# A change to a kernel

A Trainium2 kernel in raw Bass. Each change is traced through the code before it is run; then its result is given, and at the end why.

## The inputs

From the reference program:

~~~python
D_MODEL = 2048
BATCH = 1
SEQ = 256
DEPTH = 1
D_MIX = D_MODEL
SB_HEAD_DIM = 64
SB_WIDTH = D_MIX // 4
SB_HEADS = SB_WIDTH // SB_HEAD_DIM
SSM_WIDTH = D_MIX // 4
SSM_GROUP_CH = 16
SSM_GROUPS = SSM_WIDTH // SSM_GROUP_CH
SSM_STATE = 64
DIFF_WIDTH = D_MIX - SB_WIDTH - SSM_WIDTH
DIFF_HEAD_DIM = 64
DIFF_V_DIM = 2 * DIFF_HEAD_DIM
DIFF_HEADS = DIFF_WIDTH // DIFF_V_DIM
IN_COLS = 3 * SB_WIDTH + SSM_WIDTH + 3 * DIFF_WIDTH
N_GROUPS = 4
EXPERTS_PER_GROUP = 8
N_EXPERTS = N_GROUPS * EXPERTS_PER_GROUP
TOP_K_IN_GROUP = 2
D_EXPERT = D_MODEL // 4
Q_BLOCK = 128
EPS = 1e-6
kernel_name = 'hybrid_sb_s5_diffattn_hmoe'
~~~

The reference program's inputs, by name, type and shape:

~~~text
x: float32 [1, 256, 2048]
norm_mix_g: float32 [1, 2048]
w_in: float32 [1, 2048, 5120]
sb_norm_g: float32 [1, 512]
ssm_lam_re: float32 [1, 32, 64]
ssm_lam_im: float32 [1, 32, 64]
ssm_b_re: float32 [1, 32, 64, 16]
ssm_b_im: float32 [1, 32, 64, 16]
ssm_c_re: float32 [1, 32, 16, 64]
ssm_c_im: float32 [1, 32, 16, 64]
ssm_d: float32 [1, 32, 16]
ssm_log_dt: float32 [1, 32]
ssm_w_glu: float32 [1, 512, 512]
ssm_b_glu: float32 [1, 512]
ssm_norm_g: float32 [1, 512]
diff_lq1: float32 [1, 64]
diff_lk1: float32 [1, 64]
diff_lq2: float32 [1, 64]
diff_lk2: float32 [1, 64]
diff_subln_g: float32 [1, 128]
w_out: float32 [1, 2048, 2048]
norm_ffn_g: float32 [1, 2048]
router_group_w: float32 [1, 2048, 4]
router_group_b: float32 [1, 4]
router_expert_w: float32 [1, 4, 2048, 8]
router_expert_b: float32 [1, 4, 8]
expert_w1: float32 [1, 32, 2048, 512]
expert_w3: float32 [1, 32, 2048, 512]
expert_w2: float32 [1, 32, 512, 2048]
final_norm_g: float32 [2048]
~~~

## The kernel

This version passes the check below. Parts that the changes do not touch are left out, as marked.

~~~python
import concourse.bass as bass
from concourse import mybir
from contextlib import ExitStack
import math
D = 2048
T = 256
P = 128
TB = T // P
DC = D // P
SBW = D // 4
SBH = SBW // 64
SSW = D // 4
SG, SN, SC = SSW // 16, 64, 16
ST = SG * SN // P
DFH = (D - SBW - SSW) // 128
IN_COLS = 3 * SBW + SSW + 3 * (D - SBW - SSW)
NG, EPG = 4, 8
NE = NG * EPG
DE = D // 4
EC = DE // P
EPS = 1e-6
LAM_INIT = 0.8 - 0.6 * math.exp(-0.3 * 0)
QSCALE = 64 ** -0.5
NEG = -1e30
UW = 4096
SLOTS_A = 4
SLOTS_B = 6
SLOT = 64
QE = P // SLOT
ITERS = NE // QE
PASSES = T // SLOT
EXTRA = 8
BLOCKS = ([("u", 0, 3 * SBW)] + [("sbq", 0, 0), ("sbk", 0, SBW), ("sbv", 0, 2 * SBW)]
          + [(k, i, 3 * SBW + SSW + o * (D - SBW - SSW) + 512 * i)
             for i in range(2) for o, k in enumerate(("dfq", "dfk", "dfv"))])
NB = len(BLOCKS)
OUT_UNITS = [(0, 0), (1, 0), (0, 1), (1, 1), (2, 0), (2, 1), (3, 0), (3, 1)]
UNITS_A = 2 * NB + len(OUT_UNITS)
def build(nc, x, norm_mix_g, w_in, sb_norm_g, lam_re, lam_im, b_re, b_im, c_re, c_im, ssm_d, log_dt,
          w_glu, b_glu, ssm_norm_g, lq1, lk1, lq2, lk2, subln_g, w_out, norm_ffn_g,
          rg_w, rg_b, re_w, re_b, e_w1, e_w3, e_w2, final_g, out):
    F = mybir.dt.float32
    BF = mybir.dt.bfloat16
    I32 = mybir.dt.int32
    ALU = mybir.AluOpType
    ACT = mybir.ActivationFunctionType
    AX = mybir.AxisListType.X
    ds = bass.ds
    ctx = ExitStack()
    with ctx:
        def sb(name, shape, dt=F):
            return ctx.enter_context(nc.sbuf_tensor(name, shape, dt))
        def sem(name):
            return ctx.enter_context(nc.semaphore(name))
# ... lines 55 to 59 left out
        reg_s = sb("reg_s", [P, 4096])
        reg_d = sb("reg_d", [P, 8192])
        def slot(s):
            return ring4[:, s * UW:(s + 1) * UW] if s < SLOTS_A else reg_e[:, (s - SLOTS_A) * UW:(s - SLOTS_A + 1) * UW]
        def slot_of(j):
            return (j + SLOTS_A) % SLOTS_B
        def used(n_, k):
            return n_ * 6 + SLOTS_B + k
        def unit(s):
            return slot(s).rearrange("p (c n) -> p c n", n=512)
        def unit2(s):
            return slot(s).rearrange("p (c n) -> p c n", n=D)
        def v3(ap, b):
            return ap.rearrange("p (a b) -> p a b", b=b)
        xt = v3(reg_x[:, :], D)
        xnT = v3(reg_t[:, :], T)
# ... lines 76 to 125 left out
        g_mix, g_ffn = pcol[:, 0:16], pcol[:, 16:32]
# ... lines 127 to 137 left out
        rmsc = sb("rmsc", [P, 16])
# ... lines 139 to 141 left out
        psb = [ctx.enter_context(nc.psum_tensor(f"ps{i}", [P, 512], F)) for i in range(8)]
        pj, at = psb[0:4], psb[4:8]
# ... lines 144 to 160 left out
        vchain = sem("vchain")
        achain = sem("achain")
# ... lines 163 to 165 left out
        tr_done = sem("tr_done")
        tr_evac = sem("tr_evac")
# ... lines 168 to 214 left out
        lam_exp = sem("lam_exp")
        h_add = sem("h_add")
        h_sq = sem("h_sq")
        h_rs = sem("h_rs")
        hn_s = sem("hn_s")
        h_hi = sem("h_hi")
        h_r1 = sem("h_r1")
        h_mid = sem("h_mid")
        h_lo = sem("h_lo")
        rt_done = sem("rt_done")
        rt_sel = sem("rt_sel")
        rt_m = sem("rt_m")
        rt_e = sem("rt_e")
        rk_done = sem("rk_done")
        rk_ready = sem("rk_ready")
        e_sel = sem("e_sel")
        e_selw = sem("e_selw")
        e_gath = sem("e_gath")
        e_gev = sem("e_gev")
# ... lines 234 to 238 left out
        e_silu = sem("e_silu")
        e_h = sem("e_h")
# ... lines 241 to 248 left out
        hi = reg_y[:, 0:2048].bitcast(BF).rearrange("p (b d) -> p b d", d=D)
        mid = reg_y[:, 2048:4096].bitcast(BF).rearrange("p (b d) -> p b d", d=D)
        lo = reg_s[:, 0:2048].bitcast(BF).rearrange("p (b d) -> p b d", d=D)
# ... lines 252 to 269 left out
        r_gm, r_m1, r_m2, r_mx, r_gs, r_dn, r_w1, r_w2 = (r_(2 * i, 1) for i in range(8))
        r_tp, r_el, r_e1, r_e2, r_s8, r_g8, r_t8 = (r_(16 + 16 * i, EPG) for i in range(7))
        r_goh, r_xg, r_ex, r_desc = r_(128, NG), r_(136, 5), r_(146, 5), rtmp[:, 156:164]
        r_big = rtmp[:, 164:228].rearrange("p (b k e) -> p b k e", b=2, e=EPG)
        xeT = v3(reg_t[:, 0:2048], P)
        a1 = reg_t[:, 2048:2560]
        a3 = reg_t[:, 2560:3072]
        hs = reg_t[:, 3072:3328]
        hT = v3(reg_t[:, 3328:3584], SLOT)
        gT = reg_t[:, 3584:3840]
        selS = reg_t[:, 3840:3968].bitcast(BF).rearrange("p (b q s) -> p b q s", b=2, q=QE)
        selW = reg_s[:, 3840:4096].rearrange("p (b q s) -> p b q s", b=2, q=QE)
        hn = v3(reg_d[:, 0:4096], D)
        hr1 = v3(reg_d[:, 4096:8192], D)
        ye = reg_d[:, 4096:6144]
        fg = reg_d[:, 0:2048]
        junk = (reg_d[:, 2048:4096], reg_d[:, 6144:8192])
        fin = dfc[:, 0, 0:8]
        w_in_u = w_in.rearrange("l (c p) n -> p (l c) n", p=P)
        w_out_u = w_out.rearrange("l (c p) n -> p (l c) n", p=P)
        x_v = x.rearrange("o (b p) d -> p (o b) d", p=P)
        out_v = out.rearrange("o (b p) d -> p (o b) d", p=P)
        w1_v = e_w1.rearrange("l e (h c p) n -> p (l e) h c n", h=2, p=P)
        w3_v = e_w3.rearrange("l e (h c p) n -> p (l e) h c n", h=2, p=P)
        w2_v = e_w2.rearrange("l e (h c p) n -> p (l e) h c n", h=2, p=P)
        @block.sync
        def _(sp):
            for b in range(TB):
                sp.dma_start(xt[:, b, :], x_v[:, b, :]).then_inc(x_in[b], 16)
            sp.dma_start(spar[:, 0, :], lam_re.rearrange("l (j h) n -> (l j) (h n)", h=2)).then_inc(lam_in, 16)
            sp.dma_start(spar[:, 1, :], lam_im.rearrange("l (j h) n -> (l j) (h n)", h=2)).then_inc(lam_in, 16)
# ... lines 301 to 307 left out
            def later_parameters():
# ... lines 309 to 314 left out
                for k in range(NG):
                    sp.dma_start(rw[:, :, NG + EPG * k:NG + EPG * (k + 1)],
                                 re_w[:, k].rearrange("l (c p) e -> p (l c) e", p=P)).then_inc(rw_in, 16)
                sp.dma_start(rw[:, :, 0:NG], rg_w.rearrange("l (c p) e -> p (l c) e", p=P)).then_inc(rw_in, 16)
                sp.dma_start(rbias[:, 0:NG], rg_b.broadcast_to([P, NG])).then_inc(rw_in, 16)
                sp.dma_start(rbias[:, NG:], re_b.rearrange("l g e -> l (g e)").broadcast_to([P, NE])).then_inc(rw_in, 16)
            for n in range(UNITS_A):
                s = n % SLOTS_A
# ... lines 323 to 333 left out
                if n == 12:
                    sp.wait_ge(bu_done, ST)
                    for b in range(TB):
                        sp.dma_start(xt[:, b, :], x_v[:, b, :]).then_inc(x2_in, 16)
            def item(n_, e):
                for k in range(6):
                    s = slot_of(k)
                    sp.wait_ge(slot_free, n_ * 6 + k + 1)
                    w = (w1_v, w3_v, w2_v)[k // 2]
                    src = w[:, ds(e, 1), k % 2, :, :]
                    sp.dma_start(unit(s) if k < 4 else unit2(s), src.rearrange("p e c n -> p (e c) n")).then_inc(ring_in[s], 16)
# ... lines 345 to 351 left out
            for k in range(2 * TB):
                sp.wait_ge(f_out, k + 1)
                w = slice(D // 2 * (k % 2), D // 2 * (k % 2) + D // 2)
                sp.dma_start(out_v[:, k // 2, w], xt[:, k // 2, w]).then_inc(f_st, 16)
            sp.wait_ge(f_st, 16 * 2 * TB)
        @block.gpsimd
        def _(g):
            n = [0]
            def link(ins):
                n[0] += 1
                ins.then_inc(gchain, 1)
                g.wait_ge(gchain, n[0])
            G = nc.gpsimd
# ... lines 365 to 372 left out
            def pick(t, pattern, base, cm, op, fill):
                return G.affine_select(out=t, in_=t, compare_op=op, fill=fill, base=base, pattern=pattern,
                                       channel_multiplier=cm)
# ... lines 376 to 396 left out
            def rot_in(j):
                g.wait_ge(s_prod, j + 1)
                if j >= 2:
                    g.wait_ge(s_scan, j - 1)
                ab, v = s_ab[j % 2], s_v[j % 2]
                G.tensor_tensor(v[:, 0, :], ab[:, 0, 0, :], ab[:, 1, 1, :], ALU.subtract)
                G.tensor_tensor(v[:, 1, :], ab[:, 0, 1, :], ab[:, 1, 0, :], ALU.add).then_inc(s_rot, 1)
            def rot_out(j):
                g.wait_ge(s_out, j + 1)
                if j >= 2:
                    g.wait_ge(sy_used, j - 1)
                df, s = s_df[j % 2], s_s[j % 2]
                G.tensor_tensor(s[:, 0, :], df[:, 0, 0, :], df[:, 1, 1, :], ALU.add).then_inc(s_state, 1)
# ... lines 410 to 414 left out
            for j in range(ST + 1):
                if j < ST:
                    rot_in(j)
                if j >= 1:
                    rot_out(j - 1)
            g.wait_ge(sy_used, ST)
            g.wait_ge(s_state, ST)
            link(G.memset(dk[64:128, :, 0, :], 0.0))
            G.memset(dk[0:64, :, 1, :], 0.0).then_inc(dk_zero, 1)
            for b in range(TB):
                g.wait_ge(h_hi, b + 1)
                G.tensor_tensor(hr1[:, b, :], hn[:, b, :], hi[:, b, :], ALU.subtract).then_inc(h_r1, 1)
            for b in range(TB):
                g.wait_ge(h_mid, b + 1)
                G.tensor_tensor(lo[:, b, :], hr1[:, b, :], mid[:, b, :], ALU.subtract).then_inc(h_lo, 1)
        @block.scalar
        def _(a):
            A = nc.scalar
            cp = ACT.Copy
            a.wait_ge(x_in[0], 16)
            A.activation(xn[:, 0, :], xt[:, 0, :], ACT.Square, accum_out=rmsc[:, 0:1]).then_inc(xsum, 1)
            a.wait_ge(rstd_s, 1)
            A.activation(rmsc[:, 4:6], rmsc[:, 2:4], ACT.Sqrt).then_inc(achain, 1)
            a.wait_ge(rstd_s, 2)
            A.activation(xn[:, 0, :], xt[:, 0, :], cp, scale=rmsc[:, 6:7]).then_inc(xnorm, 1)
            a.wait_ge(pT_evac, 1)
            for n_ in range(DC // 2):
                a.wait_ge(tr_done, n_ + 1)
                for k in range(2):
                    c = 2 * n_ + k
                    last = A.activation(xnT[:, c, :], pj[n_ % 4][:, k * T:(k + 1) * T], cp, scale=g_mix[:, c:c + 1])
                last.then_inc(tr_evac, 1)
            def evac(n_):
                kind, i, _c = BLOCKS[n_]
# ... lines 449 to 492 left out
            a.wait_ge(nsum, 1)
            A.activation(rstd_t, at[2][:, 0:T], ACT.Sqrt, scale=1.0 / SSW, bias=lam_s[:, 6:7]).then_inc(nrt, 1)
            for hp in range(SBH // 2):
                a.wait_ge(z_done, hp + 1)
# ... lines 497 to 499 left out
                if hp == 0:
                    a.wait_ge(nrt, 1)
                A.activation(sp_e[:, :, :], sp_a[:, :, :], ACT.Exp, scale=-1.0).then_inc(z_abs, 2)
                a.wait_ge(z_abs, 6 * hp + 4)
                A.activation(sp_a[:, :, :], sp_e[:, :, :], ACT.Ln, bias=1.0).then_inc(z_abs, 2)
# ... lines 505 to 510 left out
                a.wait_ge(sbo_done, hp + 1)
                A.activation(yT[:, hp, :], at[2][:, 0:T], cp).then_inc(sbo_evac, 1)
            a.wait_ge(ny, 1)
            a.wait_ge(sbo_evac, SBH // 2)
            A.activation(nrm_sq[:, :, :], yT[:, 0:4, :], ACT.Square).then_inc(nsq, 1)
            a.wait_ge(nsum, 2)
            A.activation(rstd_t, at[3][:, 0:T], ACT.Sqrt, scale=1.0 / SBW, bias=lam_s[:, 6:7]).then_inc(nrt, 1)
            a.wait_ge(lam_sum, 1)
            A.activation(lam_s[:, 2:4], lam_s[:, 0:2], ACT.Exp).then_inc(lam_exp, 1)
            a.wait_ge(dk_zero, 2)
            a.wait_ge(glu_y, 1)
            for n_ in (5, 6):
                evac(n_)
            def df_exp(h):
                a.wait_ge(d_max, h + 1)
                nm, su = dfc[:, h % 2, 0:4], dfc[:, h % 2, 4:8]
                if h:
                    a.wait_ge(d_a, h)
                for r in range(2):
                    A.activation(df_p0[:, r * P:(r + 1) * P], at[0][:, r * P:(r + 1) * P], ACT.Exp,
                                 bias=nm[:, r:r + 1], accum_out=su[:, r:r + 1])
                for r in range(2):
                    last = A.activation(df_p1[:, r * T:(r + 1) * T], at[1][:, r * T:(r + 1) * T], ACT.Exp,
                                        bias=nm[:, 2 + r:3 + r], accum_out=su[:, 2 + r:3 + r])
                last.then_inc(d_exp, 1)
            def df_copy(h):
                a.wait_ge(d_pv, h + 1)
                A.activation(yT[:, 8 + h, :], at[3][:, (h % 2) * T:(h % 2) * T + T], cp).then_inc(d_y, 1)
            def df_squares(k):
                a.wait_ge(d_y, 4 * k + 4)
                A.activation(v3(df_sq, T), yT[:, 8 + 4 * k:12 + 4 * k, :], ACT.Square).then_inc(nsq, 1)
            def df_roots(k):
                a.wait_ge(nsum, 3 + k)
                a.wait_ge(ny, 2 + k)
                for i in range(2):
                    last = A.activation(df_rt[:, 512 * i:512 * i + 512], at[i][:, :], ACT.Sqrt, scale=1.0 / P, bias=lam_s[:, 6:7])
                last.then_inc(nrt, 1)
# ... lines 548 to 559 left out
            def h_squares(k):
                a.wait_ge(h_add, TB * (k + 1))
                w = slice(512 * k, 512 * k + 512)
                for b in range(TB):
                    last = A.activation(hr1[:, b, w], xt[:, b, w], ACT.Square, accum_out=fin[:, 4 * b + k:4 * b + k + 1])
                last.then_inc(h_sq, 1)
            def h_evac(n_):
                a.wait_ge(tr_done, DC // 2 + n_ + 1)
                for k in range(2):
                    c = 2 * n_ + k
                    last = A.activation(xnT[:, c, :], at[2 + n_ % 2][:, k * T:(k + 1) * T], cp, scale=g_ffn[:, c:c + 1])
                last.then_inc(tr_evac, 1)
            for k in range(4):
                h_squares(k)
                h_evac(2 * k)
                if k == 3:
                    a.wait_ge(h_rs, 1)
                    A.activation(rmsc[:, 4:6], rmsc[:, 2:4], ACT.Sqrt).then_inc(achain, 1)
                h_evac(2 * k + 1)
            a.wait_ge(h_rs, 2)
            for b in range(TB):
                A.activation(hn[:, b, :], xt[:, b, :], cp, scale=rmsc[:, 10 + b:11 + b]).then_inc(hn_s, 1)
                a.wait_ge(hn_s, b + 1)
                A.activation(hi[:, b, :], hn[:, b, :], cp).then_inc(h_hi, 1)
            for b in range(TB):
                a.wait_ge(h_r1, b + 1)
                A.activation(mid[:, b, :], hr1[:, b, :], cp).then_inc(h_mid, 1)
                if b == 0:
                    a.wait_ge(rt_m, 1)
                    A.activation(r_ex, r_xg, ACT.Exp).then_inc(rt_e, 1)
            a.dma_start(fg, final_g.unsqueeze(0).broadcast_to([P, D])).then_inc(fg_in, 16)
            def a_items(i_, n0, nq):
                for q in range(nq):
                    n_ = n0 + q
                    a.wait_ge(slot_free, used(n_, 2))
                    a.wait_ge(e_hT, n_ + 1)
                    A.activation(a1, psb[0][:, :], cp).then_inc(e_a1, 1)
                    a.wait_ge(e_hT, n_ + 2)
                    a.wait_ge(e_h, n_ + 1)
                    A.activation(hs, psb[2][:, 0:256], ACT.Silu).then_inc(e_silu, 1)
                    a.wait_ge(slot_free, used(n_, 6))
                    a.wait_ge(e_comb, i_ * 8 + 1)
                    for b in range(2):
                        last = A.activation(ye[64 * q:64 * q + 64, 512 * b:512 * b + 512], psb[3][64 * b:64 * b + 64, :], cp)
                    last.then_inc(e_yev, 1)
# ... lines 605 to 611 left out
            for b in range(TB):
# ... lines 613 to 617 left out
                a.wait_ge(f_rs, 2 * b + 1)
                A.activation(rmsc[:, 4 + b:5 + b], rmsc[:, 2 + b:3 + b], ACT.Sqrt).then_inc(f_sq, 1)
        @block.vector
        def _(v):
            V = nc.vector
            n = [0]
            def link(ins):
                n[0] += 1
                ins.then_inc(vchain, 1)
                v.wait_ge(vchain, n[0])
            MAGIC = 1.5 * 2.0 ** 23
# ... lines 629 to 643 left out
            V.scalar_tensor_tensor(xn[:, 1, :], xt[:, 1, :], 1.0, xt[:, 1, :], ALU.mult, ALU.mult,
                                   accum_out=rmsc[:, 1:2]).then_inc(xsum, 1)
            v.wait_ge(xsum, TB)
            V.tensor_scalar(rmsc[:, 2:4], rmsc[:, 0:2], 1.0 / D, EPS, ALU.mult, ALU.add).then_inc(rstd_s, 1)
            v.wait_ge(achain, 1)
            V.reciprocal(rmsc[:, 6:8], rmsc[:, 4:6]).then_inc(rstd_s, 1)
            v.wait_ge(rstd_s, 2)
            V.tensor_scalar(xn[:, 1, :], xt[:, 1, :], rmsc[:, 7:8], None, ALU.mult).then_inc(xnorm, 1)
            v.wait_ge(pT_done, 1)
            V.tensor_copy(pcol[:, 0:49], at[0][:, 0:49]).then_inc(pT_evac, 1)
# ... lines 654 to 659 left out
            R = lambda i: sw[:, i, :]
# ... lines 661 to 738 left out
            def ph_b(k, j):
                return ph[:, k, j, :].unsqueeze(1).broadcast_to([P, 2, T])
            def s_products(j):
                v.wait_ge(bu_done, j + 1)
                if j >= 2:
                    v.wait_ge(s_rot, j - 1)
                bu = v3(at[j % 2][:, :], T)
                V.tensor_tensor(s_ab[j % 2][:, 0, :, :], bu, ph_b(0, j), ALU.mult)
                V.tensor_tensor(s_ab[j % 2][:, 1, :, :], bu, ph_b(1, j), ALU.mult).then_inc(s_prod, 1)
            def s_scans(j):
# ... lines 749 to 763 left out
                df = s_df[j % 2]
                V.tensor_tensor(s_s[j % 2][:, 1, :], df[:, 0, 1, :], df[:, 1, 0, :], ALU.subtract).then_inc(s_im, 1)
            def s_skip(q):
                v.wait_ge(sy_used, 4 * q + 4)
                V.scalar_tensor_tensor(uT[:, q, :], uT[:, q, :], d_sk[:, q:q + 1], at[2 + q % 2][:, 0:T],
                                       ALU.mult, ALU.add).then_inc(sy_evac, 1)
# ... lines 770 to 781 left out
            def norm_four(n_, first, gain):
                v.wait_ge(nrt, n_)
                link(V.reciprocal(rstd_t, rstd_t))
                for q in range(4):
                    last = V.scalar_tensor_tensor(yT[:, first + q, :], yT[:, first + q, :], gain[:, q:q + 1], rstd_t,
                                                  ALU.mult, ALU.mult)
                last.then_inc(ny, 1)
# ... lines 789 to 806 left out
            def df_max(h):
                v.wait_ge(d_sc, h + 1)
                if h >= 2:
                    v.wait_ge(d_a, h - 1)
                mx = dfc[:, h % 2, 8:12]
                V.reduce_max(mx[:, 0:2], at[0][:, 0:2 * P].rearrange("p (r k) -> p r k", r=2), axis=AX)
                link(V.reduce_max(mx[:, 2:4], at[1][:, :].rearrange("p (r k) -> p r k", r=2), axis=AX))
                V.tensor_scalar(dfc[:, h % 2, 0:4], mx, -1.0, None, ALU.mult).then_inc(d_max, 1)
            def df_diff(h):
                v.wait_ge(d_exp, h + 1)
# ... lines 817 to 824 left out
                V.scalar_tensor_tensor(df_a[:, P:3 * P], df_p1[:, 0:T], ri[:, 2:3], df_t[:, P:3 * P],
                                       ALU.mult, ALU.subtract).then_inc(d_a, 1)
                v.wait_ge(d_tr, h + 1)
                if h:
# ... lines 829 to 835 left out
                    link(V.reciprocal(df_rt, df_rt))
                    y4 = yT[:, 5 + h:9 + h, :]
                    V.scalar_tensor_tensor(y4, y4, g_df, v3(df_rt, T), ALU.mult, ALU.mult).then_inc(ny, 1)
            v.wait_ge(x2_in, 16 * TB)
            for k in range(4):
                v.wait_ge(*((unit_used, 2 * NB + 3), (unit_used, 2 * NB + 4), (slot_free, 4), (slot_free, 6))[k])
                for b in range(TB):
                    w = slice(512 * k, 512 * k + 512)
                    V.tensor_tensor(xt[:, b, w], pj[2 * (k % 2) + b][:, :], xt[:, b, w], ALU.add).then_inc(h_add, 1)
            v.wait_ge(h_sq, 4)
            link(V.reduce_sum(rmsc[:, 8:10], v3(fin, 4), axis=AX))
            V.tensor_scalar(rmsc[:, 2:4], rmsc[:, 8:10], 1.0 / D, EPS, ALU.mult, ALU.add).then_inc(h_rs, 1)
            link(V.tensor_scalar(r_desc, iota_s[:, 0:EPG], -1.0, float(EPG), ALU.mult, ALU.add))
            v.wait_ge(achain, 2)
            V.reciprocal(rmsc[:, 10:12], rmsc[:, 4:6]).then_inc(h_rs, 1)
            v.wait_ge(h_rs, 2)
            v.wait_ge(rt_done, 1)
            v.wait_ge(rw_in, 16 * 7)
            for b in range(TB):
                last = V.scalar_tensor_tensor(lg[:, b, :], at[0][:, 36 * b:36 * b + 36], rmsc[:, 10 + b:11 + b], rbias[:, :],
                                              ALU.mult, ALU.add)
            link(last)
            def along(ap, w):
                return ap.broadcast_to([P, TB, w])
            def first_hit(dst, src, mx, w):
                link(V.reduce_max(mx, src, axis=AX))
                link(V.tensor_tensor(r_tp[:, :, 0:w], src, along(mx, w), ALU.is_ge))
                link(V.tensor_tensor(r_tp[:, :, 0:w], r_tp[:, :, 0:w], r_desc[:, 0:w].unsqueeze(1).broadcast_to([P, TB, w]), ALU.mult))
                link(V.reduce_max(r_mx, r_tp[:, :, 0:w], axis=AX))
                link(V.tensor_tensor(dst, r_tp[:, :, 0:w], along(r_mx, w), ALU.is_equal))
            o4 = [P, TB, NG, EPG]
            g4 = r_goh.unsqueeze(3).broadcast_to(o4)
            def by_group(ap):
                return ap.unsqueeze(2).broadcast_to(o4)
            first_hit(r_goh, lg[:, :, 0:NG], r_gm, NG)
            V.tensor_tensor(r_xg[:, :, 0:NG], lg[:, :, 0:NG], along(r_gm, NG), ALU.subtract)
            link(V.tensor_tensor(r_big, lg[:, :, NG:].rearrange("p b (k e) -> p b k e", e=EPG), g4, ALU.mult))
            link(V.reduce_sum(r_el, r_big.rearrange("p b k e -> p b e k"), axis=AX))
            first_hit(r_e1, r_el, r_m1, EPG)
            link(V.scalar_tensor_tensor(r_el, r_e1, NEG, r_el, ALU.mult, ALU.add))
            first_hit(r_e2, r_el, r_m2, EPG)
            V.tensor_tensor(r_xg[:, :, NG:NG + 1], r_m2, r_m1, ALU.subtract).then_inc(rt_m, 1)
            link(V.tensor_tensor(r_s8, r_e1, r_e2, ALU.add))
            sel4, gat4, selb4 = (t.rearrange("p b (k e) -> p b k e", e=EPG) for t in (sel, gat, selb))
            V.tensor_tensor(selb4, by_group(r_s8), g4, ALU.mult).then_inc(rt_sel, 1)
            V.tensor_tensor(sel4, by_group(r_s8), g4, ALU.mult)
            v.wait_ge(rt_e, 1)
            ex2 = r_ex[:, :, NG:NG + 1]
            link(V.reduce_sum(r_gs, r_ex[:, :, 0:NG], axis=AX))
            link(V.scalar_tensor_tensor(r_dn, ex2, 1.0, r_gs, ALU.add, ALU.mult))
            link(V.reciprocal(r_w1, r_dn))
            link(V.tensor_tensor(r_w2, r_w1, ex2, ALU.mult))
            V.tensor_tensor(r_g8, r_e1, along(r_w1, EPG), ALU.mult)
            link(V.tensor_tensor(r_t8, r_e2, along(r_w2, EPG), ALU.mult))
            link(V.tensor_tensor(r_g8, r_g8, r_t8, ALU.add))
            link(V.tensor_tensor(gat4, by_group(r_g8), g4, ALU.mult))
            v.wait_ge(rk_done, 1)
            rk = at[1][:, 0:2 * NE].rearrange("p (b e) -> p b e", e=NE)
            V.tensor_copy(x_cnt, at[2][:, 0:NE])
            link(V.scalar_tensor_tensor(pos, rk, 1.0, sel[:, :, :], ALU.add, ALU.mult))
            V.tensor_scalar(pos, pos, 1.0, None, ALU.subtract).then_inc(rk_ready, 1)
            v.wait_ge(rk_ready, 1)
            def extra_items():
                link(V.tensor_scalar(x_n, x_cnt, float(SLOT), None, ALU.is_gt))
                for k in range(2, PASSES):
                    link(V.scalar_tensor_tensor(x_n, x_cnt, float(SLOT * k), x_n, ALU.is_gt, ALU.add))
                link(V.tensor_tensor_scan(x_e, ones[:, 0:NE], x_n, 0.0, ALU.mult, ALU.add))
                link(V.tensor_tensor(x_c, x_e, x_n, ALU.subtract))
                V.tensor_copy(n_extra, x_e[:, NE - 1:NE])
                o8, o9 = [P, EXTRA, NE], [P, TB, EXTRA, NE]
                c8, e8 = x_c.unsqueeze(1).broadcast_to(o8), x_e.unsqueeze(1).broadcast_to(o8)
                i8 = iota_s[:, 0:EXTRA].unsqueeze(2).broadcast_to(o8)
                V.tensor_tensor(x_in_e, i8, c8, ALU.is_ge)
                link(V.tensor_tensor(x_t[:, 1], i8, e8, ALU.is_lt))
                link(V.tensor_tensor(x_in_e, x_in_e, x_t[:, 1], ALU.mult))
                link(V.tensor_tensor(x_t[:, 0], x_in_e, iota_s[:, 0:NE].unsqueeze(1).broadcast_to(o8), ALU.mult))
                link(V.reduce_sum(x_id, x_t[:, 0], axis=AX))
                V.tensor_copy(ids, x_id)
                link(V.tensor_scalar(x_c, x_c, 1.0, float(SLOT), ALU.subtract, ALU.mult))
                link(V.tensor_tensor(x_q[:, :, :], pos, x_c.unsqueeze(1).broadcast_to([P, TB, NE]), ALU.add))
                x9 = x_in_e.unsqueeze(1).broadcast_to(o9)
                link(V.tensor_tensor(x_t, x9, x_q.unsqueeze(2).broadcast_to(o9), ALU.mult))
                link(V.reduce_sum(posx[:, :, NE:], x_t, axis=AX))
                V.scalar_tensor_tensor(posx[:, :, NE:], iota_s[:, 0:EXTRA].unsqueeze(1).broadcast_to([P, TB, EXTRA]), -float(SLOT),
                                       posx[:, :, NE:], ALU.mult, ALU.add)
                link(V.tensor_tensor(x_t, x9, gat.unsqueeze(2).broadcast_to(o9), ALU.mult))
                V.reduce_sum(gatx[:, :, NE:], x_t, axis=AX).then_inc(rk_ready, 1)
                v.wait_ge(rk_ready, 2)
            v.sem_inc(e_h, 1)
            gfb = g_ffn.unsqueeze(2).broadcast_to([P, DC, P])
            def select(i_, n0, nq):
                ob3 = [P, nq, SLOT]
                for b in range(TB):
                    at_s = posx[:, b, ds(n0, nq)].unsqueeze(2).broadcast_to(ob3)
                    last = V.tensor_tensor(selS[:, b, 0:nq, :], at_s, iota_s[:, :].unsqueeze(1).broadcast_to(ob3), ALU.is_equal)
                last.then_inc(e_sel, 1)
                v.wait_ge(e_sel, i_ + 1)
                for b in range(TB):
                    w = gatx[:, b, ds(n0, nq)].unsqueeze(2).broadcast_to(ob3)
                    last = V.tensor_tensor(selW[:, b, 0:nq, :], selS[:, b, 0:nq, :], w, ALU.mult)
                last.then_inc(e_selw, 1)
            select(0, 0, QE)
            def v_items(i_, n0, nq, first=False):
                ns = nq * SLOT
                for k in range(4):
                    v.wait_ge(e_gath, i_ * 4 + k + 1)
                    V.tensor_tensor(xeT[:, 4 * k:4 * k + 4, 0:ns], v3(psb[4 + k % 2][:, :], P)[:, :, 0:ns],
                                    gfb[:, 4 * k:4 * k + 4, 0:ns], ALU.mult).then_inc(e_gev, 1)
                v.wait_ge(e_gt, i_ + 1)
                V.tensor_copy(gT[0:ns, :], psb[6][0:ns, 0:256]).then_inc(e_gtev, 1)
                for q in range(nq):
                    n_ = n0 + q
                    v.wait_ge(slot_free, used(n_, 4))
                    v.wait_ge(e_hT, n_ + 1)
                    V.tensor_copy(a3, psb[1][:, :]).then_inc(e_a3, 1)
                    if q == 0:
                        if first:
                            extra_items()
                        select(i_ + 1, n0 + nq, nq)
                    v.wait_ge(e_silu, n_ + 1)
                    V.tensor_tensor(hT[:, :, :], v3(psb[2][:, 256:512], SLOT), v3(hs, SLOT), ALU.mult).then_inc(e_h, 1)
                    v.wait_ge(slot_free, used(n_, 6))
                    v.wait_ge(e_comb, i_ * 8 + 1)
                    for b in range(2):
                        last = V.tensor_copy(ye[64 * q:64 * q + 64, 1024 + 512 * b:1536 + 512 * b],
                                             psb[4][64 * b:64 * b + 64, :])
                    last.then_inc(e_yev, 1)
                for k in range(8):
                    b, c = k // 4, k % 4
                    v.wait_ge(e_comb, i_ * 8 + k + 2)
                    w = slice(512 * c, 512 * c + 512)
                    V.tensor_tensor(xt[:, b, w], psb[6 + k % 2][:, :], xt[:, b, w], ALU.add).then_inc(e_acc, 1)
            v_items(0, 0, QE, first=True)
            with v.Fori(1, ITERS) as it:
# ... lines 970 to 977 left out
            for b in range(TB):
                v.wait_ge(f_sq, 2 * b + 1)
                link(V.reduce_sum(rmsc[:, 12 + b:13 + b], fin[:, 4 * b:4 * b + 4], axis=AX))
                V.tensor_scalar(rmsc[:, 2 + b:3 + b], rmsc[:, 12 + b:13 + b], 1.0 / D, EPS, ALU.mult, ALU.add).then_inc(f_rs, 1)
                v.wait_ge(f_sq, 2 * b + 2)
                V.reciprocal(rmsc[:, 6 + b:7 + b], rmsc[:, 4 + b:5 + b]).then_inc(f_rs, 1)
                v.wait_ge(f_rs, 2 * b + 2)
                for k in range(2):
                    w = slice(D // 2 * k, D // 2 * k + D // 2)
                    V.scalar_tensor_tensor(xt[:, b, w], xt[:, b, w], rmsc[:, 6 + b:7 + b], fg[:, w], ALU.mult, ALU.mult).then_inc(f_out, 1)
        @block.tensor
        def _(pe):
            M = nc.tensor.matmul
            TR = nc.tensor.transpose
            pe.wait_ge(cst, 1)
            for m in range(DC // 2):
                if m == 0:
                    pe.wait_ge(xnorm, TB)
                if m >= 4:
                    pe.wait_ge(tr_evac, m - 3)
                for k2 in range(2):
                    for b in range(TB):
                        c = 2 * m + k2
                        last = TR(pj[m % 4][:, k2 * T + b * P:k2 * T + b * P + P], xn[:, b, c * P:(c + 1) * P], ident[:, :])
                last.then_inc(tr_done, 1)
                if m == 1:
                    pe.wait_ge(par_in, 16 * 7)
# ... lines 1005 to 1013 left out
            def b_transpose(n_):
                if n_ == 0:
                    pe.wait_ge(b_in, 16 * 4)
                if n_ >= 2:
                    pe.wait_ge(bT_evac, n_ - 1)
                k, q = n_ // 4, n_ % 4
                TR(at[2 + n_ % 2][:, 0:P], bnat[:, k, 4 * q:4 * q + 4, :].rearrange("p a c -> p (a c)"), ident[:, :]).then_inc(bT_done, 1)
            def c_transpose(k):
                if k == 0:
                    pe.wait_ge(c_in, 16 * 4)
                    pe.wait_ge(pT_evac, 1)
                    pe.wait_ge(sp_read, 1)
                for q in range(4):
                    last = TR(at[k][:, P * q:P * q + P], (cnat, cnat2)[k][:, q, :, :].rearrange("p d n -> p (d n)"), ident[:, :])
                last.then_inc(cT_done, 1)
            def wait_unit(n_):
                pe.wait_ge(ring_in[n_ % SLOTS_A], 16 * (n_ // SLOTS_A + 1))
            def project(n_, half, ct):
# ... lines 1032 to 1034 left out
                if ct == 0:
# ... lines 1036 to 1038 left out
                    if half == 0 and n_ < 2:
                        pe.wait_ge(tr_evac, DC // 2)
                bank = pj[2 * (n_ % 2) + (ct if kind in ("sbv", "dfv") else ct // 2)]
                for c in range(8):
# ... lines 1043 to 1050 left out
            def s_in(j):
                if j == 0:
                    pe.wait_ge(bT_evac, 8)
                    pe.wait_ge(pj_evac, 1)
                    pe.wait_ge(c_ready, 2)
                if j >= 2:
                    pe.wait_ge(s_prod, j - 1)
                for k in range(2):
                    last = M(at[j % 2][:, k * T:(k + 1) * T], bpad[:, k, j, :], uT[:, j // 4, :], start=True, stop=True)
                last.then_inc(bu_done, 1)
            def s_y(j):
                pe.wait_ge(s_state, j + 1)
                pe.wait_ge(s_im, j + 1)
                q, i = j // 4, j % 4
                if q >= 2 and i == 0:
                    pe.wait_ge(sy_evac, q - 1)
                o = at[2 + q % 2][32 * i:32 * i + 32, 0:T]
                M(o, crT[:, 0, j, :], s_s[j % 2][:, 0, :], start=True, stop=False)
                last = M(o, crT[:, 1, j, :], s_s[j % 2][:, 1, :], start=False, stop=True)
                last.then_inc(sy_used, 1)
# ... lines 1071 to 1087 left out
            def glu():
                pe.wait_ge(glu_in, 16)
                pe.wait_ge(gelu_s, 4)
                for co in range(4):
                    for c in range(4):
                        last = M(at[co // 2][:, (co % 2) * T:(co % 2) * T + T], glu_w[:, c, co * P:(co + 1) * P], uT[:, c, :],
                                 start=c == 0, stop=c == 3)
                    last.then_inc(glu_done, 1)
            def sums4(n_, bank):
                pe.wait_ge(nsq, n_)
                for q in range(4):
                    last = M(bank[:, 0:T], ones[:, :], nrm_sq[:, q, :], start=q == 0, stop=q == 3)
                last.then_inc(nsum, 1)
# ... lines 1101 to 1114 left out
            def sb_cum(hp):
                pe.wait_ge(z_sp, hp + 1)
                for k in range(2):
                    z = at[k]
                    M(z[:, 0:T], tri_neg[:, :], sp_t[:, k, 0:T], start=False, stop=True, skip_group_check=True)
                    M(z[:, P:T], ones_neg[:, :], sp_t[:, k, T:T + P], start=False, stop=True, skip_group_check=True)
                    last = M(z[:, T:T + P], tri_neg[:, :], sp_t[:, k, T:T + P], start=False, stop=True, skip_group_check=True)
                last.then_inc(z_cum, 1)
            def sb_out(hp):
                pe.wait_ge(z_w, hp + 1)
                if hp:
                    pe.wait_ge(sbo_evac, hp)
                else:
                    pe.wait_ge(nrt, 1)
                for k in range(2):
                    h = 2 * hp + k
                    o = at[2][64 * k:64 * k + 64, :]
                    M(o[:, 0:T], sv[:, 0, 64 * h:64 * h + 64], sb_w[:, k, 0:T], start=True, stop=True)
                    last = M(o[:, P:T], sv[:, 1, 64 * h:64 * h + 64], sb_w[:, k, T:T + P], start=False, stop=True, skip_group_check=True)
                last.then_inc(sbo_done, 1)
# ... lines 1135 to 1179 left out
            def df_tr(h):
                pe.wait_ge(d_a, h + 1)
                if h:
                    pe.wait_ge(d_aT, h)
                for k in range(3):
                    last = TR(at[2][:, k * P:(k + 1) * P], df_a[:, k * P:(k + 1) * P], ident[:, :])
                last.then_inc(d_tr, 1)
            def df_out(h):
                pe.wait_ge(d_aT, h + 1)
                if h:
                    pe.wait_ge(d_y, h)
                o = at[3][:, (h % 2) * T:(h % 2) * T + T]
                M(o, dv[:, 0, h * P:(h + 1) * P], df_aT[:, 0:T], start=True, stop=True)
                M(o[:, P:T], dv[:, 1, h * P:(h + 1) * P], df_aT[:, T:T + P], start=False, stop=True,
                  skip_group_check=True).then_inc(d_pv, 1)
            def df_sums(k):
                pe.wait_ge(nsq, 3 + k)
                pe.wait_ge(d_exp, 4 * k + 4)
                for i in range(2):
                    last = M(at[i][:, :], ones[:, :], df_sq[:, 512 * i:512 * i + 512], start=True, stop=True)
                last.then_inc(nsum, 1)
# ... lines 1201 to 1248 left out
            def h_transpose(k):
                pe.wait_ge(h_add, TB * (k + 1))
                for m in (2 * k, 2 * k + 1):
                    if m >= 2:
                        pe.wait_ge(tr_evac, DC // 2 + m - 1)
                    for k2 in range(2):
                        for b in range(TB):
                            c = 2 * m + k2
                            last = TR(at[2 + m % 2][:, k2 * T + b * P:k2 * T + b * P + P], xt[:, b, c * P:(c + 1) * P], ident[:, :])
                    last.then_inc(tr_done, 1)
            def h_logits(k):
                pe.wait_ge(tr_evac, DC // 2 + 2 * k + 2)
                if k == 0:
                    pe.wait_ge(rw_in, 16 * 7)
                for c in range(4 * k, 4 * k + 4):
                    for b in range(TB):
                        last = M(at[0][:, 36 * b:36 * b + 36], xnT[:, c, b * P:(b + 1) * P], rw[:, c, :],
                                 start=c == 0 and b == 0, stop=c == DC - 1, skip_group_check=True)
                if k == 3:
                    last.then_inc(rt_done, 1)
# ... lines 1269 to 1277 left out
            h_logits(2)
            h_transpose(3)
            h_logits(3)
            pe.wait_ge(rt_sel, 1)
            M(at[1][:, 0:NE], before_b[:, :], selb[:, 0, :], start=True, stop=True)
            M(at[1][:, NE:2 * NE], before_b[:, :], selb[:, 1, :], start=True, stop=False)
            M(at[1][:, NE:2 * NE], ones_b[:, :], selb[:, 0, :], start=False, stop=True)
            M(at[2][:, 0:NE], ones_b[:, :], selb[:, 0, :], start=True, stop=False)
            M(at[2][:, 0:NE], ones_b[:, :], selb[:, 1, :], start=False, stop=True).then_inc(rk_done, 1)
            pe.wait_ge(h_lo, TB)
            pe.sem_inc(e_hT, 1)
            pe.sem_inc(e_comb, 1)
            pe.sem_inc(e_yev, 1)
            def landed(n_, k):
                s = slot_of(k)
                base = 16 * (UNITS_A // SLOTS_A) if s < SLOTS_A else 0
                pe.wait_ge(ring_in[s], n_ * 16 + base + 16)
                return s
            def pe_items(i_, n0, nq):
                ns = nq * SLOT
                pe.wait_ge(e_sel, i_ + 1)
                for c in range(DC):
                    if c % 4 == 0 and c >= 8:
                        pe.wait_ge(e_gev, i_ * 4 + c // 4 - 1)
                    k = 0
                    for part in (hi, mid, lo):
                        for b in range(TB):
                            last = M(psb[4 + (c // 4) % 2][:, (c % 4) * P:(c % 4) * P + ns], part[:, b, c * P:(c + 1) * P],
                                     selS[:, b, 0:nq, :].rearrange("p q s -> p (q s)"), start=k == 0, stop=k == 5)
                            k += 1
                    if c % 4 == 3:
                        last.then_inc(e_gath, 1)
                pe.wait_ge(e_selw, i_ + 1)
                for b in range(TB):
                    last = TR(psb[6][:, b * P:b * P + P], selW[:, b, :, :].rearrange("p q s -> p (q s)"), ident[:, :])
                last.then_inc(e_gt, 1)
                pe.wait_ge(e_gev, i_ * 4 + 4)
                pe.wait_ge(e_gtev, i_ + 1)
                for q in range(nq):
                    n_ = n0 + q
# ... lines 1318 to 1331 left out
                    last.then_inc(e_hT, 1)
                    pe.wait_ge(e_h, n_ + 2)
                    pe.wait_ge(e_yev, n_ * 2 + 1)
                    for half in range(2):
# ... lines 1336 to 1341 left out
                        last.then_inc(slot_free, 1)
                pe.wait_ge(e_yev, n0 * 2 + 2 * nq + 1)
                for k in range(8):
                    b, c = k // 4, k % 4
                    if k >= 2:
                        pe.wait_ge(e_acc, i_ * 8 + k - 1)
                    M(psb[6 + k % 2][:, :], gT[:, b * P:b * P + P], ye[:, 512 * c:512 * c + 512],
                      start=True, stop=True).then_inc(e_comb, 1)
# ... lines 1350 to 1356 left out
_INS = ['x', 'norm_mix_g', 'w_in', 'sb_norm_g', 'ssm_lam_re', 'ssm_lam_im', 'ssm_b_re', 'ssm_b_im', 'ssm_c_re',
# ... lines 1358 to 1360 left out
_OUTS = [((1, T, D), 'float32')]
def kernel(**inputs):
# ... lines 1363 to 1368 left out
    for name in _INS:
        a = _np.ascontiguousarray(inputs[name])
        arrays[f"in_{name}_dram"] = a
        args.append(nc.dram_tensor(f"in_{name}_dram", a.shape, _mybir.dt.from_np(a.dtype), kind="ExternalInput").ap())
    for i, (shape, dtype) in enumerate(_OUTS):
        dt = _mybir.dt.from_np(_np.dtype(dtype))
        args.append(nc.dram_tensor(f"out_{i}_dram", shape, dt, kind="ExternalOutput").ap())
# ... lines 1376 to 1380 left out
~~~

## The check

Each version is built for the chip and then run in the instruction-level simulator with its race detector on. The run must end, and the outputs must be finite and agree with the reference within bounds. A version can fail by a data race, a semaphore race, a deadlock, NaN or inf, wrong values, a read of memory that it has not written, or a refusal by the build. The simulator fills memory that was never written with NaN and refuses most reads of bytes that still belong to an earlier tile.

## Change 1, to the kernel above

~~~diff
--- before.py
+++ after.py
@@ -221,6 +221,7 @@
         h_r1 = sem("h_r1")
         h_mid = sem("h_mid")
         h_lo = sem("h_lo")
+        h_lo_v = sem("h_lo_v")
         rt_done = sem("rt_done")
         rt_sel = sem("rt_sel")
         rt_m = sem("rt_m")
@@ -281,6 +282,8 @@
         selW = reg_s[:, 3840:4096].rearrange("p (b q s) -> p b q s", b=2, q=QE)
         hn = v3(reg_d[:, 0:4096], D)
         hr1 = v3(reg_d[:, 4096:8192], D)
+        def piece(t, u):
+            return t[:, u % 2, D // 2 * (u // 2):D // 2 * (u // 2) + D // 2]
         ye = reg_d[:, 4096:6144]
         fg = reg_d[:, 0:2048]
         junk = (reg_d[:, 2048:4096], reg_d[:, 6144:8192])
@@ -421,12 +424,17 @@
             g.wait_ge(s_state, ST)
             link(G.memset(dk[64:128, :, 0, :], 0.0))
             G.memset(dk[0:64, :, 1, :], 0.0).then_inc(dk_zero, 1)
-            for b in range(TB):
-                g.wait_ge(h_hi, b + 1)
-                G.tensor_tensor(hr1[:, b, :], hn[:, b, :], hi[:, b, :], ALU.subtract).then_inc(h_r1, 1)
-            for b in range(TB):
-                g.wait_ge(h_mid, b + 1)
-                G.tensor_tensor(lo[:, b, :], hr1[:, b, :], mid[:, b, :], ALU.subtract).then_inc(h_lo, 1)
+            def h_rest(u):
+                g.wait_ge(h_hi, u + 1)
+                G.tensor_tensor(piece(hr1, u), piece(hn, u), piece(hi, u), ALU.subtract).then_inc(h_r1, 1)
+            def h_low(u):
+                g.wait_ge(h_mid, u + 1)
+                G.tensor_tensor(piece(lo, u), piece(hr1, u), piece(mid, u), ALU.subtract).then_inc(h_lo, 1)
+            for u in range(3):
+                h_rest(u)
+            h_low(1)
+            h_rest(3)
+            h_low(3)
         @block.scalar
         def _(a):
             A = nc.scalar
@@ -572,21 +580,28 @@
             for k in range(4):
                 h_squares(k)
                 h_evac(2 * k)
-                if k == 3:
-                    a.wait_ge(h_rs, 1)
-                    A.activation(rmsc[:, 4:6], rmsc[:, 2:4], ACT.Sqrt).then_inc(achain, 1)
-                h_evac(2 * k + 1)
+                if k < 3:
+                    h_evac(2 * k + 1)
+            a.wait_ge(h_rs, 1)
+            A.activation(rmsc[:, 4:6], rmsc[:, 2:4], ACT.Sqrt).then_inc(achain, 1)
             a.wait_ge(h_rs, 2)
-            for b in range(TB):
-                A.activation(hn[:, b, :], xt[:, b, :], cp, scale=rmsc[:, 10 + b:11 + b]).then_inc(hn_s, 1)
-                a.wait_ge(hn_s, b + 1)
-                A.activation(hi[:, b, :], hn[:, b, :], cp).then_inc(h_hi, 1)
-            for b in range(TB):
-                a.wait_ge(h_r1, b + 1)
-                A.activation(mid[:, b, :], hr1[:, b, :], cp).then_inc(h_mid, 1)
-                if b == 0:
-                    a.wait_ge(rt_m, 1)
-                    A.activation(r_ex, r_xg, ACT.Exp).then_inc(rt_e, 1)
+            def h_high(u):
+                A.activation(piece(hn, u), piece(xt, u), cp, scale=rmsc[:, 10 + u % 2:11 + u % 2]).then_inc(hn_s, 1)
+                a.wait_ge(hn_s, u + 1)
+                A.activation(piece(hi, u), piece(hn, u), cp).then_inc(h_hi, 1)
+            def h_middle(u):
+                a.wait_ge(h_r1, u + 1)
+                A.activation(piece(mid, u), piece(hr1, u), cp).then_inc(h_mid, 1)
+            h_high(0)
+            h_high(1)
+            h_middle(0)
+            h_high(2)
+            h_middle(1)
+            h_high(3)
+            h_middle(2)
+            h_middle(3)
+            a.wait_ge(rt_m, 1)
+            A.activation(r_ex, r_xg, ACT.Exp).then_inc(rt_e, 1)
             a.dma_start(fg, final_g.unsqueeze(0).broadcast_to([P, D])).then_inc(fg_in, 16)
             def a_items(i_, n0, nq):
                 for q in range(nq):
@@ -842,6 +857,11 @@
                 for b in range(TB):
                     w = slice(512 * k, 512 * k + 512)
                     V.tensor_tensor(xt[:, b, w], pj[2 * (k % 2) + b][:, :], xt[:, b, w], ALU.add).then_inc(h_add, 1)
+            v.wait_ge(tr_done, DC)
+            for k in range(2):
+                c = DC - 2 + k
+                last = V.tensor_scalar(xnT[:, c, :], at[3][:, k * T:(k + 1) * T], g_ffn[:, c:c + 1], None, ALU.mult)
+            last.then_inc(tr_evac, 1)
             v.wait_ge(h_sq, 4)
             link(V.reduce_sum(rmsc[:, 8:10], v3(fin, 4), axis=AX))
             V.tensor_scalar(rmsc[:, 2:4], rmsc[:, 8:10], 1.0 / D, EPS, ALU.mult, ALU.add).then_inc(h_rs, 1)
@@ -878,17 +898,7 @@
             link(V.tensor_tensor(r_s8, r_e1, r_e2, ALU.add))
             sel4, gat4, selb4 = (t.rearrange("p b (k e) -> p b k e", e=EPG) for t in (sel, gat, selb))
             V.tensor_tensor(selb4, by_group(r_s8), g4, ALU.mult).then_inc(rt_sel, 1)
-            V.tensor_tensor(sel4, by_group(r_s8), g4, ALU.mult)
-            v.wait_ge(rt_e, 1)
-            ex2 = r_ex[:, :, NG:NG + 1]
-            link(V.reduce_sum(r_gs, r_ex[:, :, 0:NG], axis=AX))
-            link(V.scalar_tensor_tensor(r_dn, ex2, 1.0, r_gs, ALU.add, ALU.mult))
-            link(V.reciprocal(r_w1, r_dn))
-            link(V.tensor_tensor(r_w2, r_w1, ex2, ALU.mult))
-            V.tensor_tensor(r_g8, r_e1, along(r_w1, EPG), ALU.mult)
-            link(V.tensor_tensor(r_t8, r_e2, along(r_w2, EPG), ALU.mult))
-            link(V.tensor_tensor(r_g8, r_g8, r_t8, ALU.add))
-            link(V.tensor_tensor(gat4, by_group(r_g8), g4, ALU.mult))
+            link(V.tensor_tensor(sel4, by_group(r_s8), g4, ALU.mult))
             v.wait_ge(rk_done, 1)
             rk = at[1][:, 0:2 * NE].rearrange("p (b e) -> p b e", e=NE)
             V.tensor_copy(x_cnt, at[2][:, 0:NE])
@@ -923,18 +933,34 @@
                 v.wait_ge(rk_ready, 2)
             v.sem_inc(e_h, 1)
             gfb = g_ffn.unsqueeze(2).broadcast_to([P, DC, P])
-            def select(i_, n0, nq):
+            def select_slots(i_, n0, nq):
                 ob3 = [P, nq, SLOT]
                 for b in range(TB):
                     at_s = posx[:, b, ds(n0, nq)].unsqueeze(2).broadcast_to(ob3)
                     last = V.tensor_tensor(selS[:, b, 0:nq, :], at_s, iota_s[:, :].unsqueeze(1).broadcast_to(ob3), ALU.is_equal)
                 last.then_inc(e_sel, 1)
+            def select_weights(i_, n0, nq):
+                ob3 = [P, nq, SLOT]
                 v.wait_ge(e_sel, i_ + 1)
                 for b in range(TB):
                     w = gatx[:, b, ds(n0, nq)].unsqueeze(2).broadcast_to(ob3)
                     last = V.tensor_tensor(selW[:, b, 0:nq, :], selS[:, b, 0:nq, :], w, ALU.mult)
                 last.then_inc(e_selw, 1)
-            select(0, 0, QE)
+            select_slots(0, 0, QE)
+            for u in (0, 2):
+                v.wait_ge(h_mid, u + 1)
+                V.tensor_tensor(piece(lo, u), piece(hr1, u), piece(mid, u), ALU.subtract).then_inc(h_lo_v, 1)
+            v.wait_ge(rt_e, 1)
+            ex2 = r_ex[:, :, NG:NG + 1]
+            link(V.reduce_sum(r_gs, r_ex[:, :, 0:NG], axis=AX))
+            link(V.scalar_tensor_tensor(r_dn, ex2, 1.0, r_gs, ALU.add, ALU.mult))
+            link(V.reciprocal(r_w1, r_dn))
+            link(V.tensor_tensor(r_w2, r_w1, ex2, ALU.mult))
+            V.tensor_tensor(r_g8, r_e1, along(r_w1, EPG), ALU.mult)
+            link(V.tensor_tensor(r_t8, r_e2, along(r_w2, EPG), ALU.mult))
+            link(V.tensor_tensor(r_g8, r_g8, r_t8, ALU.add))
+            link(V.tensor_tensor(gat4, by_group(r_g8), g4, ALU.mult))
+            select_weights(0, 0, QE)
             def v_items(i_, n0, nq, first=False):
                 ns = nq * SLOT
                 for k in range(4):
@@ -948,12 +974,13 @@
                     v.wait_ge(slot_free, used(n_, 4))
                     v.wait_ge(e_hT, n_ + 1)
                     V.tensor_copy(a3, psb[1][:, :]).then_inc(e_a3, 1)
+                    v.wait_ge(e_silu, n_ + 1)
+                    V.tensor_tensor(hT[:, :, :], v3(psb[2][:, 256:512], SLOT), v3(hs, SLOT), ALU.mult).then_inc(e_h, 1)
                     if q == 0:
                         if first:
                             extra_items()
-                        select(i_ + 1, n0 + nq, nq)
-                    v.wait_ge(e_silu, n_ + 1)
-                    V.tensor_tensor(hT[:, :, :], v3(psb[2][:, 256:512], SLOT), v3(hs, SLOT), ALU.mult).then_inc(e_h, 1)
+                        select_slots(i_ + 1, n0 + nq, nq)
+                        select_weights(i_ + 1, n0 + nq, nq)
                     v.wait_ge(slot_free, used(n_, 6))
                     v.wait_ge(e_comb, i_ * 8 + 1)
                     for b in range(2):
@@ -1284,7 +1311,6 @@
             M(at[1][:, NE:2 * NE], ones_b[:, :], selb[:, 0, :], start=False, stop=True)
             M(at[2][:, 0:NE], ones_b[:, :], selb[:, 0, :], start=True, stop=False)
             M(at[2][:, 0:NE], ones_b[:, :], selb[:, 1, :], start=False, stop=True).then_inc(rk_done, 1)
-            pe.wait_ge(h_lo, TB)
             pe.sem_inc(e_hT, 1)
             pe.sem_inc(e_comb, 1)
             pe.sem_inc(e_yev, 1)
@@ -1297,6 +1323,9 @@
                 ns = nq * SLOT
                 pe.wait_ge(e_sel, i_ + 1)
                 for c in range(DC):
+                    if c % 8 == 0:
+                        pe.wait_ge(h_lo, c // 8 + 1)
+                        pe.wait_ge(h_lo_v, c // 8 + 1)
                     if c % 4 == 0 and c >= 8:
                         pe.wait_ge(e_gev, i_ * 4 + c // 4 - 1)
                     k = 0
~~~

### Trace

1. The hunks, in order.
   - New semaphore `h_lo_v`.
   - New view helper `piece(t, u)`, giving block `u % 2` and column half `u // 2`.
   - GpSimd: two-block `hr1`/`lo` loops become `h_rest(0..2)`, `h_low(1)`, `h_rest(3)`, `h_low(3)`; semaphores `h_hi`, `h_r1`, `h_mid`, `h_lo`.
   - ScalarE: `h_evac(7)` goes; `Sqrt` follows `h_evac(6)`; `hn`/`hi`/`mid` come in four pieces; `Exp` of `r_xg` comes last.
   - VectorE: evacuates `at[3]` into `xnT` chunks 14 and 15, incrementing `tr_evac`.
   - VectorE: the gate arithmetic moves behind `select_slots(0, 0, QE)` and two `lo` pieces; `sel4` is now linked.
   - VectorE: `select` is split in two; in `v_items`, `hT` precedes `extra_items` and the next selection.
   - PE: `h_lo >= TB` goes; waits on `h_lo` and `h_lo_v` stand at `c % 8 == 0`.

2. `tr_evac` now has two producers. Can a wait be met by the wrong one? Early increments make 8. ScalarE adds `h_evac(0..6)`, reaching 15, and VectorE adds one, for 16. `h_transpose` waits for 8+m-1: at m=6 that is 13, at m=7 it is 14. VectorE first waits `tr_done >= 16`, which needs m=7 already transposed, so its increment cannot serve 13 or 14. `h_logits(2)` waits 14 and runs before `h_transpose(3)`. `h_logits(3)` waits 16, the whole total, so both producers are required. No wait asks for 15. Closed.

3. Is the VectorE evacuation right? The m=7 transpose writes `at[2 + 7 % 2]` = `at[3]`, with k2=0 in columns 0:256 and k2=1 in 256:512. VectorE reads `at[3][:, k*T:(k+1)*T]` into chunks 14+k with `g_ffn[:, c:c+1]`, the same product as before. One PSUM input, a [P,1] scalar and an SBUF fp32 output are legal. ScalarE may meanwhile read `at[2]`, which is another bank, and PE's next writes, in `h_logits(3)`, wait for `tr_evac >= 16`. Earlier ScalarE use of that part of `reg_t` is ordered by `tr_evac >= 14`, then `tr_done`. Closed.

4. Does the new wait close a cycle? VectorE waits `tr_done >= 16` before `h_rs`. PE needs `h_add >= 8`, already issued by VectorE, and `tr_evac >= 14`, from `h_evac(5)`. ScalarE reaches `h_evac(5)` without `h_rs`. After `h_evac(6)` ScalarE waits `h_rs >= 1`, for which VectorE needs `h_sq >= 4` and `tr_done`; both precede that wait. No cycle.

5. The four-piece pipeline run by hand. ScalarE: high 0, high 1, middle 0 (`h_r1 >= 1`), high 2, middle 1 (2), high 3, middle 2 (3), middle 3 (4). GpSimd: rest 0 (`h_hi >= 1`), rest 1 (2), rest 2 (3), low 1 (`h_mid >= 2`), rest 3 (`h_hi >= 4`), low 3 (`h_mid >= 4`). Rest 2 needs high 2, which needs only rest 0. Low 1 needs middle 1, which needs rest 1. Rest 3 needs high 3, placed after middle 1. Middle 3 needs rest 3, and low 3 follows. All advance.

6. Are the pieces' values and indices right? u=0..3 gives (block, columns) (0, 0:1024), (1, 0:1024), (0, 1024:2048), (1, 1024:2048). The scale is `rmsc[:, 10 + u % 2]`, the matching block. Every quarter of `lo` is written once: 1 and 3 by GpSimd, 0 and 2 by VectorE. All operands are SBUF. Closed.

7. Are the same-engine reads of `hr1` ordered? GpSimd low 1 reads what rest 1 wrote, and `h_mid >= 2` follows ScalarE's wait `h_r1 >= 2`. Low 3 is covered by 4 and 4. VectorE low 0 waits `h_mid >= 1`, behind `h_r1 >= 1`; low 2 waits 3, behind 3. The earlier `Square` output into `hr1` is ScalarE work ahead of `h_hi`. Closed.

8. PE reads of `hi`, `mid`, `lo`. For c=0..7 the columns end at 1024, so pieces 0 and 1. `h_lo >= 1` means low 1, behind `h_mid >= 2` and `h_hi >= 3`. `h_lo_v >= 1` means low 0. For c=8..15, `h_lo >= 2` is low 3 and `h_lo_v >= 2` is low 2, behind `h_mid` 4 and 3. On later items both stay at 2 and the waits pass. One producer per semaphore. Closed.

9. With the old PE wait gone, can PE overwrite router PSUM? The gather writes `psb[4]` and `psb[5]`, that is `at[0]` and `at[1]`; the weight transpose writes `psb[6]` = `at[2]`. PE first waits `e_sel >= 1`. VectorE raises it after the logits read of `at[0]`, the `x_cnt` copy from `at[2]`, the linked `pos` from `at[1]`, and `rk_ready >= 1`. The reads are done. Closed.

10. `selS` lies on `reg_t[:, 3840:3968]`, over chunk 15 of `xnT`. PE's last read is in `h_logits(3)`, and VectorE waited `rt_done >= 1` before selecting. Closed.

11. Buffers reused after the split. `fg` is `hn` block 0; its DMA follows ScalarE's `h_r1 >= 4`, so every GpSimd read of `hn` is finished, and each rest also followed the corresponding `hi` through `h_hi`. `ye` is `hr1` block 0, read by VectorE low 0 and 2; its writers wait `slot_free >= used(n_, 6)`, raised only after PE passed `h_lo_v >= 2`. The early `e_hT`, `e_comb` and `e_yev` increments stand beside `slot_free` waits for the ScalarE and VectorE consumers, so they release nothing alone. Closed.

12. The moved gate arithmetic. VectorE raises `rt_m` before it waits `h_mid`; ScalarE waits `rt_m` after middle 3; VectorE then waits `rt_e`. No cycle. `sel4` is linked before `pos` reads `sel`. `gat4` is linked before `select_weights(0, ...)` reads `gatx`, and before `extra_items` reads `gat`. Apart from `r_ex`, which ScalarE's `Exp` writes, the printed `r_` views stay unwritten in between: `select_slots` writes `selS`, the low pieces write `lo`. Where `x_cnt`, `pos` and `gat` live is in left-out lines; overlap of `x_cnt` with a live `r_` view cannot be tested.

13. `v_items` reordering. `hT` waits `e_silu >= n_+1`; `Silu` needs `e_h >= n_+1`, with the 1 from `v.sem_inc(e_h, 1)` for n_=0, and `e_hT >= n_+2`, which rests on `a1` and `a3`, both already issued. Neither needs the next selection. PE needs `e_sel >= i_+2` only at the next item. `selS` and `selW` are rewritten after the item's gather and transpose: `e_gath` and `e_gt` were waited for. The interior PE lines are left out, but `hT` only moves earlier relative to the selection work. Closed.

14. Weighing. No fault follows from the printed lines. The riskiest new access is PE's read of `lo` written by two engines; the pair `pe.wait_ge(h_lo, c // 8 + 1)` and `pe.wait_ge(h_lo_v, c // 8 + 1)` closes it at both halves. What remains is hidden aliasing of `x_cnt` or the extra-item temporaries. The forecast is a pass.

Verdict before the run: it passes the check (chance of passing: 88 in 100).

### Result

The version passed the check.

## Why change 1 passed

A near version failed with a data race:

~~~text
RaceCondition: Single-core race (core 0)
READ(reg_s) without proper synchronization with prior op WRITE(reg_s) which is DVE instruction #433, but this READ is only synchronized with DVE instructions through #432.
Prior Instruction I-1736 : DVE TensorTensor out=[dt.float32@reg_s_set+2128:[[4096, 128], [1, 64]]] in=[dt.float32@reg_s_set+2432:[[4096, 128], [8, 2], [0, 4], [1, 8]], dt.float32@reg_s_set+2480:[[4096, 128], [1, 8], [0, 8]]] op=AluOpType.mult 
[cut]
~~~

From that version to this one:

~~~diff
--- before.py
+++ after.py
@@ -899,5 +899,5 @@
             sel4, gat4, selb4 = (t.rearrange("p b (k e) -> p b k e", e=EPG) for t in (sel, gat, selb))
             V.tensor_tensor(selb4, by_group(r_s8), g4, ALU.mult).then_inc(rt_sel, 1)
-            V.tensor_tensor(sel4, by_group(r_s8), g4, ALU.mult)
+            link(V.tensor_tensor(sel4, by_group(r_s8), g4, ALU.mult))
             v.wait_ge(rk_done, 1)
             rk = at[1][:, 0:2 * NE].rearrange("p (b e) -> p b e", e=NE)
~~~

The easiest place to break was `sel`. `sel4` writes it, and `pos` reads `sel[:, :, :]` later on the same engine. Before the change, the gate arithmetic stood between them, and its `link(...)` waits on `vchain` came after the `sel4` product. Change 1 moves that arithmetic behind `select_slots(0, 0, QE)`. The waits left in front of `pos` are then `v.wait_ge(rk_done, 1)`, which descends from `rt_sel`, incremented by the preceding `selb4` product, and the new link.

The near version lacked that link. Its message names DVE #433, a multiply writing 64 floats of `reg_s`, with the read ordered only through #432. The sizes fit `sel4` (2 blocks of 32 experts) and #432 fits `selb4`. The reader is cut off; it is likely `pos`. The versions differ in one line, so `link(V.tensor_tensor(sel4, ...))` is what orders the read.

The rule comes from the message and agrees with the Trainium skill's VectorE page: the pipeline drain does not make a same-engine read-after-write safe. That page also reports that one intervening DVE op removed the stale read it measured. The `x_cnt` copy stands between here, so harm on a chip without the link is unclear and not run.

The trace in hindsight. Step 12 decided it: "`sel4` is linked before `pos` reads `sel`" is the line the near version lacked. It gave this one sentence and did not say that the moved gate chain had supplied the protection. Step 14 put the `lo` reads first instead; their two waits do hold.

One clause of step 11 is false: no printed ScalarE or VectorE line waits on `e_yev`. Its early increment serves PE's own `pe.wait_ge(e_yev, n_ * 2 + 1)`, which stands beside a wait on `e_h`, not on `slot_free`. The slip does not touch the verdict. Recounted: `tr_evac` totals 8 + 7 + 1 = 16, and waits ask for at most 14 before 16.

Steps 11 and 13 rested partly on left-out PE lines, and step 12 left open where `x_cnt`, `pos` and `gat` live. The pass settles these doubts for the simulator's run only.

To carry over. When a block of linked VectorE instructions is moved away from between a write and a later read on that engine, check which remaining wait covers the write itself, since a wait descending from the preceding instruction's increment stops one short.
